# A change to a kernel

A Trainium2 kernel in raw Bass for eight cores. Each change is traced through the code before it is run; then its result is given, and at the end why.

## The inputs

From the reference program:

~~~python
D_MODEL = 1024
BATCH = 8
SEQ = 4096
DEPTH = 1
MIX_WIDTH = D_MODEL
ATT_HEAD_DIM = 64
ATT_HEADS = (MIX_WIDTH // 2) // ATT_HEAD_DIM
ATT_KV_HEADS = max(1, ATT_HEADS // 4)
ATT_GROUP = ATT_HEADS // ATT_KV_HEADS
ATT_SCALE = ATT_HEAD_DIM ** -0.5
WINDOW = 128
BLOCK = WINDOW
N_BUCKETS = 32
MAX_DISTANCE = 128
HG_DK = 128
HG_DV = 128
HG_HEADS = (MIX_WIDTH // 2) // HG_DV
CHUNK = 64
N_EXPERTS = 32
TOP_K = 4
D_FF = D_MODEL
SWIGLU_LIMIT = 7.0
SWIGLU_ALPHA = 1.702
EPS = 1e-5
ATT_Q = ATT_HEADS * ATT_HEAD_DIM
ATT_KV = ATT_KV_HEADS * ATT_HEAD_DIM
HG_K = HG_HEADS * HG_DK
HG_V = HG_HEADS * HG_DV
OUT_IN = ATT_Q + HG_V
IN_SIZES = (ATT_Q, ATT_KV, ATT_KV, HG_K, HG_K, HG_V, HG_V)
IN_COLS = sum(IN_SIZES)
IN_SPLITS = tuple(sum(IN_SIZES[:j + 1]) for j in range(len(IN_SIZES) - 1))
kernel_name = 'hymba_swa_sink_hgrn2_moe_adaln'
def setup_inputs(seed: int = 0) -> dict:
    key = jax.random.key(seed)
    ks = jax.random.split(key, 24)
    f32 = jnp.float32
    L = DEPTH
    def nrm(k, shape, scale):
        return scale * jax.random.normal(k, shape, f32)
    return {
        'x': nrm(ks[0], (BATCH, SEQ, D_MODEL), 1.0),
        'c': nrm(ks[1], (BATCH, D_MODEL), 1.0),
        'w_ada': nrm(ks[2], (L, D_MODEL, 6 * D_MODEL), 0.5 * D_MODEL ** -0.5),
        'b_ada': nrm(ks[3], (L, 6 * D_MODEL), 0.02),
        'g_mix': 1.0 + nrm(ks[4], (L, D_MODEL), 0.02),
        'w_in': nrm(ks[5], (L, D_MODEL, IN_COLS), D_MODEL ** -0.5),
        'b_in': nrm(ks[6], (L, IN_COLS), 0.02),
        'attn_sinks': nrm(ks[7], (L, ATT_HEADS), 0.5),
        'rel_bias': nrm(ks[8], (N_BUCKETS, ATT_HEADS), 0.5),
        'hg_lb': nrm(ks[9], (L + 1, HG_K), 1.0),
        'hg_norm_w': 1.0 + nrm(ks[10], (L, HG_DV), 0.02),
        'w_out': nrm(ks[11], (L, OUT_IN, D_MODEL), OUT_IN ** -0.5),
        'b_out': nrm(ks[12], (L, D_MODEL), 0.02),
        'g_ffn': 1.0 + nrm(ks[13], (L, D_MODEL), 0.02),
        'w_router': nrm(ks[14], (L, D_MODEL, N_EXPERTS), D_MODEL ** -0.5),
        'b_router': nrm(ks[15], (L, N_EXPERTS), 0.01),
        'w_gate_up': nrm(ks[16], (L, N_EXPERTS, D_MODEL, 2 * D_FF), D_MODEL ** -0.5),
        'b_gate_up': nrm(ks[17], (L, N_EXPERTS, 2 * D_FF), 0.02),
        'w_down': nrm(ks[18], (L, N_EXPERTS, D_FF, D_MODEL), D_FF ** -0.5),
        'b_down': nrm(ks[19], (L, N_EXPERTS, D_MODEL), 0.02),
        'g_final': 1.0 + nrm(ks[20], (D_MODEL,), 0.02),
    }
~~~

## The kernel

This version passes the check below. Parts that the changes do not touch are left out, as marked.

~~~python
import contextlib
import math
import numpy as np
import concourse.bass as bass
import concourse.mybir as mybir
from concourse.bass_utils import run_bass_kernel_spmd
F32 = mybir.dt.float32
BF16 = mybir.dt.bfloat16
AF = mybir.ActivationFunctionType
ALU = mybir.AluOpType
AX = mybir.AxisListType
D = 1024
NE = 32
EPS = 1e-5
ATT_SCALE = 64 ** -0.5
IN_COLS = 2816
NEG = -30000.0
PV_C, PV_GMIX, PV_GFFN, PV_BADA, PV_BIN, PV_BQ, PV_LB, PV_NW, PV_SINK, PV_BGU = 0, 8, 16, 24, 72, 94, 98, 106, 107, 111
NPV = PV_BGU + 512
TT = 256
STRIDE = 4096 + TT
NS = TT // 128
MAXT = 4 * 4096 // TT + NE // 2
HHALF = D // 2
I32 = mybir.dt.int32
U32 = mybir.dt.uint32
class _Op:
    __slots__ = ("stream", "fn", "dma", "deps", "sig", "tok", "after", "ns", "lat", "act_set", "n", "path")
OP_NS = {"pe": 230, "act": 620, "dve": 700, "pool": 1270, "sp": 80}
LAT_NS = {"pe": 250, "act": 180, "dve": 120, "pool": 180, "sp": 0}
class Sched:
    STREAMS = ("pe", "act", "dve", "pool", "sp")
    def __init__(self):
        self.ops = {s: [] for s in self.STREAMS}
        self.last_write = {}
        self.readers = {}
        self.dma_counts = {}
        self.last_dma = {}
        self.recorded = []
    def add(self, stream, fn, r=(), w=(), dma=None, ns=None, lat=None, act_set=None):
        op = _Op()
        op.ns = ns if ns is not None else (950 if stream == "pool" and dma else OP_NS[stream])
        op.lat = lat if lat is not None else (4000 if dma else LAT_NS[stream])
        op.act_set, op.n = act_set, len(self.recorded)
        self.recorded.append(op)
        op.stream, op.fn, op.dma, op.sig, op.tok = stream, fn, dma is not None, False, None
        pr = [x for x in r if x.startswith("pb")]
        if pr:
# ... lines 49 to 51 left out
        for x in r:
            d = self.last_write.get(x)
            if d is not None:
                deps[id(d)] = (d, True)
        for x in w:
            d = self.last_write.get(x)
            if d is not None and id(d) not in deps:
                deps[id(d)] = (d, False)
            for rd in self.readers.get(x, ()):
# ... lines 61 to 63 left out
        op.after = [d for d, raw in deps.values()]
# ... lines 65 to 101 left out
        free = {s: 0 for s in self.STREAMS}
# ... lines 103 to 149 left out
    def emit(self, nc, es, tag):
        for s in self.STREAMS:
            c = 0
            for op in self.ops[s]:
                if not op.dma and op.sig:
                    c += 1
                    op.tok = (("eng", s), c)
        keys = [("eng", s) for s in self.STREAMS] + [("dma", k) for k in self.dma_counts]
        sems = {}
        for k in keys:
            sems[k] = es.enter_context(nc.semaphore("%s_%s_%s" % (tag, k[0], k[1])))
        with nc.Block() as block:
            sched = self
            def run_stream(s, eng):
                waited = {}
                for op in sched.ops[s]:
                    need = {}
                    for d in op.deps:
                        k, v = d.tok
                        if k[0] == "dma" and k[1].startswith("T:"):
                            v = sched.dma_counts[k[1]]
                        if need.get(k, 0) < v:
                            need[k] = v
                    for k, v in need.items():
                        if waited.get(k, 0) < v:
                            eng.wait_ge(sems[k], v)
                            waited[k] = v
                    ins = op.fn(eng)
                    if op.dma:
                        ins.then_inc(sems[op.tok[0]], 16)
                    elif op.sig:
                        ins.then_inc(sems[op.tok[0]], 1)
                if s == "sp":
                    for k, c in sched.dma_counts.items():
                        if waited.get(("dma", k), 0) < c:
                            eng.wait_ge(sems[("dma", k)], c)
            @block.tensor
            def _(e):
                run_stream("pe", e)
            @block.scalar
            def _(e):
                run_stream("act", e)
            @block.vector
            def _(e):
                run_stream("dve", e)
            @block.gpsimd
            def _(e):
                run_stream("pool", e)
            @block.sync
            def _(e):
                run_stream("sp", e)
def moe(nc, keep, gt2bc, AB, pv, identb, cnt, w_gu, w_dn, hs, ys):
    with contextlib.ExitStack() as es:
        def sb(name, shape, dt=F32):
            return es.enter_context(nc.sbuf_tensor(name, list(shape), dt))
        def sem(name):
            return keep.enter_context(nc.semaphore("m_" + name))
        NW = 3
        WG = [sb("WG%d" % i, [128, 8, 2 * D], BF16) for i in range(NW)]
        WD = [sb("WD%d" % i, [128, 8, D], BF16) for i in range(NW)]
        hrow = sb("hrow", [128, NS, D], BF16)
        hTm = sb("hTm", [128, 8, TT], BF16)
        aTm = sb("aTm", [128, 8, TT], BF16)
        GB = sb("GB", [128, 2, TT])
        UB = sb("UB", [128, 3, TT])
        SB_ = sb("SB", [128, 2, TT])
        XB = sb("XB", [128, 2, TT])
        Y = sb("Y", [128, NS, D])
        ZT = sb("ZT", [128, HHALF], BF16)
        PG = [es.enter_context(nc.psum_tensor("pg%d" % i, [128, 512], F32)) for i in range(2)]
        PT = [es.enter_context(nc.psum_tensor("pt%d" % i, [128, 4, TT], BF16)) for i in range(2)]
        PD = [es.enter_context(nc.psum_tensor("pd%d" % i, [128, 512], F32)) for i in range(2 * NS)]
        zr, hld, hfree, hTr, tr_, gur, guf, gr, sgr, dv, actr, dr, yr, yst, wf = [
            sem(n) for n in ("zr", "hld", "hfree", "hTr", "tr", "gur", "guf", "gr", "sgr", "dv", "actr", "dr", "yr", "yst", "wf")]
        wl, wd, fl = [[sem("%s%d" % (n, i)) for i in range(NW)] for n in ("wl", "wd", "fl")]
        def take(e, s, n=1):
            e.wait_ge(s, n).then_inc(s, -n)
        def free(e, v):
            h = v.val
            if isinstance(h, bass.RegisterHandles):
                h = h.handles[0]
            e.free_register(h)
        def each_tile(e, regs, ex, body):
            for reg, c in zip(regs, (NE + ex, 2 * NE + ex)):
                e.reg_load(reg, cnt[0:1, c:c + 1])
            with e.If_ne(regs[0], 0):
                with e.Fori(0, regs[0]) as i:
                    body(NS)
                free(e, i)
            e.end_ifs()
            with e.If_ne(regs[1], 0):
                body(1)
            e.end_ifs()
        def counts(e):
            return e.alloc_register("nfull"), e.alloc_register("nhalf")
        with nc.Block() as block:
            @block.sync
            def _(e):
                regs = counts(e)
                n = e.alloc_register("nrows")
                row = e.alloc_register("row")
                frow = e.alloc_register("frow")
                def rows_at(reg, w, act):
                    v = e.snap(reg, min_val=0, max_val=NE * STRIDE - w)
                    for hsj, c0, c1 in hs:
                        act(hsj[bass.DynSlice(v, w), :], c0, c1)
                    vc = e.get_value_cache()
                    free(e, vc.lookup(v * HHALF))
                    free(e, vc.lookup(v * HHALF * 2))
                    free(e, v)
                def fill(ex):
                    e.reg_load(n, cnt[0:1, ex:ex + 1])
                    e.reg_add(frow, n, ex * STRIDE)
                    rows_at(frow, 128, lambda ap, c0, c1: e.dma_start(out=ap, in_=ZT[:, :]).then_inc(fl[ex % NW], 16))
                def load(ns):
                    take(e, hfree)
                    rows_at(row, ns * 128, lambda ap, c0, c1: e.dma_start(
                        out=hrow[:, 0:ns, c0:c1], in_=ap.rearrange("(s p) c -> p s c", p=128)).then_inc(hld, 16))
                    e.reg_add(row, row, ns * 128)
                e.wait_ge(zr, 1)
                for ex in range(NW):
                    fill(ex)
                for ex in range(NE):
                    e.wait_ge(fl[ex % NW], 32 * (ex // NW + 1))
                    e.reg_mov(row, ex * STRIDE)
                    each_tile(e, regs, ex, load)
                    if ex + NW < NE:
                        fill(ex + NW)
                take(e, hfree)
                for hsj, c0, c1 in hs:
                    e.dma_start(out=hrow[:, 0, c0:c1], in_=hsj[0:128, :]).then_inc(hld, 16)
            def transposes(e):
                take(e, hld, 32)
                for sub in range(NS):
                    for kc in range(8):
                        ins = e.transpose(out=PT[kc // 4][:, kc % 4, sub * 128:(sub + 1) * 128], in_=hrow[:, sub, kc * 128:(kc + 1) * 128], identity=identb[:, :])
                ins.then_inc(tr_, 1)
            @block.tensor
            def _(e):
                regs = counts(e)
                e.wait_ge(zr, 1)
                transposes(e)
                for ex in range(NE):
                    W, WDs = WG[ex % NW], WD[ex % NW]
                    def body(ns):
                        w = ns * 128
                        take(e, hTr)
                        for c in range(8):
                            take(e, guf)
                            for gu in range(2):
                                for kc in range(8):
                                    ins = e.matmul(PG[c % 2][:, gu * w:(gu + 1) * w], lhsT=W[:, kc, c * 256 + gu:c * 256 + 256:2], rhs=hTm[:, kc, 0:w],
                                                   start=(kc == 0), stop=(kc == 7))
                            ins.then_inc(gur, 1)
                        transposes(e)
                        for kc in range(8):
                            take(e, actr)
                            for sub in range(ns):
                                for dh in range(2):
                                    ins = e.matmul(PD[sub * 2 + dh][:, :], lhsT=aTm[:, kc, sub * 128:(sub + 1) * 128],
                                                   rhs=WDs[:, kc, dh * 512:(dh + 1) * 512], start=(kc == 0), stop=(kc == 7))
                        ins.then_inc(dr, 1)
                    e.wait_ge(wl[ex % NW], 64 * (ex // NW + 1))
                    e.wait_ge(wd[ex % NW], 32 * (ex // NW + 1))
                    each_tile(e, regs, ex, body)
            def evict_T(e):
                take(e, tr_)
                for kc in range(8):
                    ins = e.activation(out=hTm[:, kc, :], in_=PT[kc // 4][:, kc % 4, :], func=AF.Identity,
                                       scale=AB[:, 16 + kc:17 + kc], bias=AB[:, 24 + kc:25 + kc])
                ins.then_inc(hTr, 1)
                e.sem_inc(hfree, 1)
            @block.scalar
            def _(e):
                regs = counts(e)
                row = e.alloc_register("yrow")
                e.reg_mov(row, 0)
                e.sem_inc(hfree, 1)
                evict_T(e)
                def body(ns):
                    w = ns * 128
                    for c in range(8):
                        take(e, gr)
                        e.activation(out=SB_[:, c % 2, 0:w], in_=GB[:, c % 2, 0:w], func=AF.Sigmoid, scale=1.702).then_inc(sgr, 1)
                    evict_T(e)
                    take(e, yr)
                    v = e.snap(row, min_val=0, max_val=MAXT * TT - w)
                    e.dma_start(out=ys[bass.DynSlice(v, w), :].rearrange("(s p) c -> p s c", p=128), in_=Y[:, 0:ns, :]).then_inc(yst, 16)
                    vc = e.get_value_cache()
                    free(e, vc.lookup(v * D))
                    free(e, vc.lookup(v * D * 4))
                    free(e, v)
                    e.reg_add(row, row, w)
                for ex in range(NE):
                    each_tile(e, regs, ex, body)
                e.wait_ge(yst, 16)
            @block.vector
            def _(e):
                regs = counts(e)
                e.sem_inc(guf, 2)
                e.sem_inc(yst, 16)
                for ex in range(NE):
                    def body(ns):
                        w = ns * 128
                        def mul_sig(c):
                            take(e, sgr)
                            e.tensor_tensor(out=XB[:, c % 2, 0:w], in0=GB[:, c % 2, 0:w], in1=SB_[:, c % 2, 0:w], op=ALU.mult).then_inc(dv, 1)
                        def act_out(c):
                            take(e, dv)
                            e.scalar_tensor_tensor(out=aTm[:, c, 0:w], in0=UB[:, c % 3, 0:w], scalar=8.0, in1=XB[:, c % 2, 0:w],
                                                   op0=ALU.min, op1=ALU.mult).then_inc(actr, 1)
                        for c in range(8):
                            bc = PV_BGU + ex * 16 + c * 2
                            if c >= 2:
                                act_out(c - 2)
                            take(e, gur)
                            e.tensor_scalar(GB[:, c % 2, 0:w], PG[c % 2][:, 0:w], pv[:, bc:bc + 1], 7.0, op0=ALU.add, op1=ALU.min).then_inc(gr, 1)
                            e.tensor_scalar(UB[:, c % 3, 0:w], PG[c % 2][:, w:2 * w], pv[:, bc + 1:bc + 2], -6.0, op0=ALU.add, op1=ALU.max).then_inc(guf, 1)
                            if c >= 1:
                                mul_sig(c - 1)
                        mul_sig(7)
                        act_out(6)
                        act_out(7)
                        take(e, yst, 16)
                        take(e, dr)
                        for sub in range(ns):
                            for dh in range(2):
                                ins = e.tensor_tensor(out=Y[:, sub, dh * 512:(dh + 1) * 512], in0=PD[sub * 2 + dh][:, :],
                                                      in1=gt2bc[:, dh * 512:(dh + 1) * 512], op=ALU.mult)
                        ins.then_inc(yr, 1)
                    each_tile(e, regs, ex, body)
                    e.sem_inc(wf, 1)
            @block.gpsimd
            def _(e):
                def load_w(ex):
                    b = ex % NW
                    for q in range(4):
                        e.dma_start(out=WG[b][:, 2 * q:2 * q + 2, :],
                                    in_=w_gu[ex, q * 256:(q + 1) * 256, :].rearrange("(k p) n -> p k n", p=128)).then_inc(wl[b], 16)
                    for q in range(2):
                        e.dma_start(out=WD[b][:, 4 * q:4 * q + 4, :],
                                    in_=w_dn[ex, q * 512:(q + 1) * 512, :].rearrange("(k p) n -> p k n", p=128)).then_inc(wd[b], 16)
                e.memset(hrow[:, 1, :], 0.0)
                e.memset(ZT[:, :], 0.0).then_inc(zr, 1)
                for ex in range(NE):
                    if ex >= NW:
                        e.wait_ge(wf, ex - NW + 1)
                    load_w(ex)
def final(nc, keep, acc, ys, gfin, W4a, IDa, POSa, adj, iota_e, out, SEQ):
    S = Sched()
    NB = 5
    NG = 5
    NT = SEQ // 128
    with contextlib.ExitStack() as es:
        def sb(name, shape, dt=F32):
            return es.enter_context(nc.sbuf_tensor(name, list(shape), dt))
        XF = sb("XF", [128, NB, D])
        G = sb("G", [128, NG * 4, D])
        OF = sb("OF", [128, 2, D])
        SQ = sb("SQf", [128, D], BF16)
        gfbc = sb("gfbc", [128, D])
        st = sb("st", [128, 3 * NB])
        OH = sb("OHf", [128, 4 * (NT - 1), NE])
        PF = sb("PF", [128, NT, 4])
        PI = sb("PI", [128, NT, 4], I32)
        S.add("sp", lambda e: e.dma_start(out=gfbc[:, :], in_=gfin.partition_broadcast(128)), w=["gf"], dma="gf")
        def rows_of(t0, t1):
            n4 = 4 * (t1 - t0)
            oh = OH[:, 0:n4, :]
            ida, pf, pi, pos = [a[:, t0:t1, :].rearrange("p t k -> p (t k)") for a in (IDa, PF, PI, POSa)]
            pin = ["PI%d" % t for t in range(t0, t1)]
            S.add("dve", lambda e: e.tensor_tensor(out=oh, in0=iota_e.unsqueeze(1).to_broadcast([128, n4, NE]),
                                                   in1=ida.unsqueeze(2).to_broadcast([128, n4, NE]), op=ALU.is_equal), w=["OH"])
            S.add("dve", lambda e: e.tensor_tensor(out=oh, in0=oh, in1=adj[:, :].unsqueeze(1).to_broadcast([128, n4, NE]), op=ALU.mult),
                  r=["OH"], w=["OH"])
            S.add("dve", lambda e: e.tensor_reduce(out=pf, in_=oh, axis=AX.X, op=ALU.add), r=["OH"], w=["PF"])
            S.add("dve", lambda e: e.tensor_tensor(out=pi, in0=pf, in1=pos, op=ALU.add), r=["PF"], w=pin)
        def load(t):
            b = t % NB
            S.add("sp", lambda e: e.dma_start(out=XF[:, b, :], in_=acc[t * 128:(t + 1) * 128, :]), w=["X%d" % b], dma="x%d" % b)
        def gather(t):
            for k in range(4):
                gk = (t % NG) * 4 + k
                S.add("pool", lambda e, k=k, gk=gk: e.indirect_dma_start(out=G[:, gk, :], out_offset=None, in_=ys,
                                                                         in_offset=bass.IndirectOffsetOnAxis(ap=PI[:, t, k:k + 1], axis=0)),
                      r=["PI%d" % t], w=["G%d" % gk], dma="g%d" % gk)
        def combine(t):
            b = t % NB
            ss, rs, rstd = st[:, 3 * b:3 * b + 1], st[:, 3 * b + 1:3 * b + 2], st[:, 3 * b + 2:3 * b + 3]
            for k in range(4):
                gk = (t % NG) * 4 + k
                S.add("dve", lambda e, k=k, gk=gk: e.scalar_tensor_tensor(out=XF[:, b, :], in0=G[:, gk, :], scalar=W4a[:, t, k:k + 1],
                                                                          in1=XF[:, b, :], op0=ALU.mult, op1=ALU.add),
                      r=["G%d" % gk, "X%d" % b], w=["X%d" % b])
            S.add("act", lambda e: e.activation(out=SQ[:, :], in_=XF[:, b, :], func=AF.Square, accum_out=ss), r=["X%d" % b], w=["SQ", "ss%d" % b])
            S.add("act", lambda e: e.activation(out=rs, in_=ss, func=AF.Ln, scale=1.0 / D, bias=EPS), r=["ss%d" % b], w=["rs%d" % b])
            S.add("act", lambda e: e.activation(out=rstd, in_=rs, func=AF.Exp, scale=-0.5), r=["rs%d" % b], w=["rt%d" % b])
        def finish(t):
            b, o = t % NB, t % 2
            rstd = st[:, 3 * b + 2:3 * b + 3]
            S.add("dve", lambda e: e.scalar_tensor_tensor(out=OF[:, o, :], in0=XF[:, b, :], scalar=rstd, in1=gfbc[:, :], op0=ALU.mult, op1=ALU.mult),
                  r=["X%d" % b, "rt%d" % b, "gf"], w=["O%d" % o])
            S.add("act", lambda e: e.dma_start(out=out[t * 128:(t + 1) * 128, :], in_=OF[:, o, :]), r=["O%d" % o], w=["out%d" % t], dma="o%d" % o)
        rows_of(0, 1)
        rows_of(1, NT)
        for t in range(min(NB, NT)):
            load(t)
        for t in range(min(NG, NT)):
            gather(t)
        for t in range(NT):
            combine(t)
            if t + NG < NT:
                gather(t + NG)
            if t >= 1:
                finish(t - 1)
                if t - 1 + NB < NT:
                    load(t - 1 + NB)
        finish(NT - 1)
        S.emit(nc, keep, "f")
def build(SEQ=4096):
    nc = bass.Bass("TRN2", target_bir_lowering=False)
    NGRP = SEQ // 1024
    def din(name, shape):
        return nc.dram_tensor(name, list(shape), F32, kind="ExternalInput").ap()
# ... lines 474 to 482 left out
    cst = din("cst", [128, 640])
    cst2 = din("cst2", [128, 256])
    w_out = din("w_out", [D, D])
    w_router = din("w_router", [D, NE])
    brt = din("brt", [1, NE])
    w_gu = din("w_gu", [NE, D, 2 * D])
    w_dn = din("w_dn", [NE, D, D])
    b_dn = din("b_dn", [NE, D])
    gfin = din("gfin", [1, D])
    out = nc.dram_tensor("out", [SEQ, D], F32, kind="ExternalOutput").ap()
    scr = nc.dram_tensor("scr", [8, 2, 129 * 255], F32, kind="Internal").ap()
    hs = [(nc.dram_tensor("hs%d" % j, [NE * STRIDE, HHALF], BF16, kind="Internal").ap(), j * HHALF, (j + 1) * HHALF) for j in range(2)]
    ys = nc.dram_tensor("ys", [MAXT * TT, D], F32, kind="Internal").ap()
    acc = nc.dram_tensor("acc", [SEQ, D], F32, kind="Internal").ap()
    S = Sched()
    lane_stack = []
    def A(stream, fn, r=(), w=(), dma=None, **kw):
        if lane_stack:
            lane_stack[-1].append((stream, fn, tuple(r), tuple(w), dma, kw))
        else:
            S.add(stream, fn, r=r, w=w, dma=dma, **kw)
    def record(*calls):
        lane_stack.append([])
        for f, *args in calls:
            f(*args)
        return lane_stack.pop()
    def weave(*lanes):
        lanes = [ln for ln in lanes if ln]
        pos = [0] * len(lanes)
        while True:
            live = [i for i in range(len(lanes)) if pos[i] < len(lanes[i])]
            if not live:
                break
            i = min(live, key=lambda j: pos[j] / len(lanes[j]))
            stream, fn, r, w, dm, kw = lanes[i][pos[i]]
            A(stream, fn, r=r, w=w, dma=dm, **kw)
            pos[i] += 1
    with contextlib.ExitStack() as keep, contextlib.ExitStack() as es:
        def sbk(name, shape, dt=F32):
            return keep.enter_context(nc.sbuf_tensor(name, list(shape), dt))
        def sb(name, shape, dt=F32):
            return es.enter_context(nc.sbuf_tensor(name, list(shape), dt))
        def psum(name, shape, dt=F32):
            return es.enter_context(nc.psum_tensor(name, list(shape), dt))
        NTOK = SEQ // 128
        NSL = SEQ // 512
        gt2bc = sbk("gt2bc", [128, D])
        pv = sbk("pv", [128, NPV])
        identb = sbk("identb", [128, 128], BF16)
        cnt = sbk("cnt", [1, 3 * NE], I32)
        W4a = sbk("W4a", [128, NTOK, 4])
        IDa = sbk("IDa", [128, NTOK, 4])
        POSa = sbk("POSa", [128, NTOK, 4])
        cst2t = sbk("cst2t", [128, 256])
        adj = sbk("adj", [128, NE])
        AB = sbk("AB", [128, 32])
        x1 = sb("x1", [128, 2, D])
        x3 = sb("x3", [128, 4, D])
        xn = sb("xn", [128, 2, D], BF16)
        hT = sb("hT", [128, 8, 512], BF16)
        hx = sb("hx", [128, 2, D], BF16)
        RING = 4
        ring = sb("ring", [128, RING, 8, 256], BF16)
        Wd = sb("Wd", [128, 8, D], BF16)
        HG = sb("HG", [128, 12, 512])
        G2 = sb("G2", [128, 9, 512])
        AT = sb("AT", [128, 2, 512])
        den = sb("den", [128, 2, 256])
        PTb = sb("PTb", [128, 4, 512], BF16)
        BS = sb("BS", [128, 7, 512], BF16)
        XSb = sb("XSb", [128, 4, 512], BF16)
        E = sb("E", [128, 2, 8, 128])
# ... lines 555 to 575 left out
        KDT = sb("KDT", [128, 4, 128], BF16)
        state = sb("state", [128, 4, 128])
        ST = sb("ST", [128, 7, 128])
        statebf = sb("statebf", [128, 4, 128], BF16)
        SBF = sb("SBF", [128, 7, 128], BF16)
        comb = sb("comb", [128, 2, NE])
        CT = sb("CT", [32, 128])
# ... lines 583 to 585 left out
        PB = [psum("pb%d" % i, [128, 512]) for i in range(7)]
        PBh = psum("pbh", [128, 1024], BF16)
        N0, N1, S0, AV, G0, G1, R0 = range(7)
        def pbn(i):
            return "pb%d" % i
        lbd, lb, oml, esink = sm[:, 8:12], sm[:, 12:16], sm[:, 16:20], sm[:, 20:24]
        def rings(n):
            c = [0]
            def nxt():
                c[0] += 1
                return (c[0] - 1) % n
            return nxt
# ... lines 598 to 600 left out
        DQ0, E0, EB0, BC0, EK0, OS0 = 0, 2, 4, 6, 7, 8
        def dma(eng, out_, in_, r=(), w=(), key=None, **kw):
            A(eng, lambda e: e.dma_start(out=out_, in_=in_), r=r, w=w, dma=key, **kw)
        def v3(ap, c=4):
            return ap.rearrange("p (c q) -> p c q", c=c)
        def lowp(fn):
            def g(e):
                with nc.allow_low_precision("sum of masked terms with one non-zero, or small integers"):
                    return fn(e)
            return g
        def hg(i):
            return HG[:, i, :]
        def g2(i):
            return G2[:, i, :]
        HGN = ["hg%d" % i for i in range(12)]
# ... lines 616 to 725 left out
        def stats(xt, xres, junk, jres, col, tag):
            c0 = sm[:, col:col + 1]
            A("act", lambda e: e.activation(out=junk, in_=xt, func=AF.Square, accum_out=c0), r=xres, w=jres + ["ss" + tag], ns=1250)
            A("act", lambda e: e.activation(out=c0, in_=c0, func=AF.Ln, scale=1.0 / D, bias=EPS), r=["ss" + tag], w=["ss" + tag], ns=200, act_set="ex")
            A("act", lambda e: e.activation(out=c0, in_=c0, func=AF.Exp, scale=-0.5), r=["ss" + tag], w=["ss" + tag], ns=200, act_set="ex")
            return c0
        def load_w(blk):
            k = w_next()
            dma("pool", ring[:, k, :, :], w_in[:, blk * 256:(blk + 1) * 256].rearrange("(kc p) n -> p kc n", p=128), w=["ring%d" % k], key="ring%d" % k, lat=6000)
            return k
        def fm(k, c0, pb):
            for kc in range(8):
                A("pe", lambda e, kc=kc: e.matmul(PB[pb][:, :], lhsT=ring[:, k, kc, c0:c0 + 128], rhs=hT[:, kc, :], start=(kc == 0), stop=(kc == 7)),
                  r=["ring%d" % k] + ["hT%d" % t for t in range(2)], w=[pbn(pb)])
        def nbank():
            return (N0, N1)[nb_next()]
        def gbank():
            return (G0, G1)[gb_next()]
# ... lines 744 to 815 left out
        def attention(s):
            p = s % 2
            for i in range(4):
# ... lines 819 to 837 left out
                for hf in range(2):
# ... lines 839 to 860 left out
                    A("dve", lambda e, d=d, hf=hf, i=i: e.tensor_tensor(out=aT[:, hf * 2:hf * 2 + 2, i * 128:(i + 1) * 128], in0=v3(PB[AV][:, 0:256], 2),
                                                                       in1=v3(den[:, d, :], 2), op=ALU.mult),
                      r=[pbn(AV), "den%d" % d], w=["aT"], ns=420)
        def halves(ap, BL):
            q = ap.rearrange("p (n j) -> p n j", j=BL)
            return q[:, :, BL // 2:BL], q[:, :, 0:BL // 2]
        def hgrn(s, h):
            p = s % 2
            slot = h
            QF, GS, SG = hg(slot), hg(4 + slot), hg(8 + slot)
# ... lines 871 to 968 left out
        def outproj(s):
            for i in range(4):
                t = s * 4 + i
                dma("sp", x3[:, i, :], x[t * 128:(t + 1) * 128, :], w=["x3_%d" % i], key="xb%d" % i)
                for dh in range(2):
                    pb = nbank()
                    mms = [(aT[:, c, i * 128:(i + 1) * 128], Wd[:, c, dh * 512:(dh + 1) * 512], ["aT", "Wd0"]) for c in range(4)]
                    mms += [(mTh[:, h, i * 128:(i + 1) * 128], Wd[:, 4 + h, dh * 512:(dh + 1) * 512], ["mTh%d" % h, "Wd1"]) for h in range(4)]
                    mms += [(onesb[0:1, :], rows[0:1, dh * 512:(dh + 1) * 512], ["onesb", "rows0"])]
                    for n_, (l_, r_, res) in enumerate(mms):
                        A("pe", lambda e, l_=l_, r_=r_, pb=pb, st_=(n_ == 0), sp_=(n_ == len(mms) - 1): e.matmul(PB[pb][:, :], lhsT=l_, rhs=r_, start=st_, stop=sp_),
                          r=res, w=[pbn(pb)])
                    A("dve", lambda e, pb=pb, dh=dh, i=i: e.tensor_tensor(out=x3[:, i, dh * 512:(dh + 1) * 512], in0=PB[pb][:, :],
                                                                       in1=x3[:, i, dh * 512:(dh + 1) * 512], op=ALU.add),
                      r=[pbn(pb), "x3_%d" % i], w=["x3_%d" % i])
        LG, M8, NM, SMC, EX = rt[:, 0:32], rt[:, 32:40], rt[:, 40:41], rt[:, 41:42], rt[:, 44:48]
        OH, OW, RK = rt[:, 64:192], rt[:, 192:320], rt[:, 320:352]
        I8, POSI = iu[:, 0:8], iu[:, 8:12]
        iota_e, ebase = cst2t[:, 128:160], cst2t[:, 160:192]
        def ke(ap):
            return ap.rearrange("p (k e) -> p k e", k=4)
        def ek(ap):
            return ap.rearrange("p (k e) -> p e k", k=4)
        def overk(ap):
            return ap.unsqueeze(1).to_broadcast([128, 4, NE])
        def overe(ap):
            return ap.unsqueeze(2).to_broadcast([128, 4, NE])
        def router(t):
            i = t % 4
            xt, xr = x3[:, i, :], "x3_%d" % i
            b = t % 2
            hxn = "hx%d" % b
            cb, cbn = comb[:, b, :], "comb%d" % b
            W4, IF4, POS = W4a[:, t, :], IDa[:, t, :], POSa[:, t, :]
            for q in range(2):
# ... lines 1004 to 1007 left out
                A("act", lambda e, q=q: e.copy(out=xT[:, q * 4:(q + 1) * 4, :], in_=v3(PB[R0][:, :])), r=[pbn(R0)], w=["xT%d" % q])
            rstd = stats(xt, [xr], hx[:, b, :], [hxn], 26 + b, "r%d" % b)
            A("act", lambda e: e.activation(out=hx[:, b, :], in_=xt, func=AF.Copy, scale=rstd), r=[xr, "ssr%d" % b], w=[hxn], ns=1150)
            for kc in range(8):
                A("pe", lambda e, kc=kc: e.matmul(PB[R0][:, 0:NE], lhsT=xT[:, kc, :], rhs=wr[:, kc, :], start=(kc == 0), stop=(kc == 7)),
                  r=["xT%d" % (kc // 4), "wr"], w=[pbn(R0)], ns=250)
            A("dve", lambda e: e.scalar_tensor_tensor(out=LG, in0=PB[R0][:, 0:NE], scalar=rstd, in1=brbc[:, :], op0=ALU.mult, op1=ALU.add),
              r=[pbn(R0), "brbc", "ssr%d" % b], w=["LG"], ns=200)
            A("dve", lambda e: e.max(out=M8, in_=LG), r=["LG"], w=["M8"], ns=200)
            A("dve", lambda e: e.max_index(out=I8, in_max=M8, in_values=LG), r=["LG", "M8"], w=["I8"], ns=280)
            A("dve", lambda e: e.tensor_scalar(NM, M8[:, 0:1], -1.0, None, op0=ALU.mult), r=["M8"], w=["NM"], ns=140)
            A("act", lambda e: e.activation(out=EX, in_=M8[:, 0:4], func=AF.Exp, bias=NM), r=["M8", "NM"], w=["EX"], ns=250, act_set="ex")
            A("dve", lambda e: e.tensor_copy(out=IF4, in_=I8[:, 0:4]), r=["I8"], w=["IF4"], ns=170)
            A("dve", lambda e: e.tensor_tensor(out=ke(OH), in0=overk(iota_e), in1=overe(IF4), op=ALU.is_equal), r=["IF4", "cst2"], w=["OH"], ns=290)
            A("dve", lowp(lambda e: e.tensor_reduce(out=selb[:, 0, :], in_=ek(OH), axis=AX.X, op=ALU.add)), r=["OH"], w=["sel"], ns=380)
            A("pe", lambda e: e.matmul(PB[R0][:, 0:NE], lhsT=utri[:, :], rhs=selb[:, 0, :], start=True, stop=False), r=["utri", "sel"], w=[pbn(R0)], ns=100)
            A("pe", lambda e: e.matmul(PB[R0][:, 0:NE], lhsT=onesb[:, :], rhs=selb[:, 1, :], start=False, stop=True), r=["onesb", "selsum"], w=[pbn(R0)], ns=100)
            A("dve", lambda e: e.tensor_tensor(out=RK, in0=PB[R0][:, 0:NE], in1=ebase, op=ALU.add), r=[pbn(R0), "cst2"], w=["RK"], ns=190)
            A("dve", lowp(lambda e: e.tensor_tensor(out=selb[:, 1, :], in0=selb[:, 1, :], in1=selb[:, 0, :], op=ALU.add)), r=["sel", "selsum"], w=["selsum"], ns=170)
            A("dve", lambda e: e.tensor_tensor(out=ke(OW), in0=ke(OH), in1=overk(RK), op=ALU.mult), r=["OH", "RK"], w=["OW"], ns=290)
            A("dve", lambda e: e.tensor_reduce(out=POS, in_=ke(OW), axis=AX.X, op=ALU.add), r=["OW"], w=["POS"], ns=290)
            A("dve", lambda e: e.tensor_copy(out=POSI, in_=POS), r=["POS"], w=["POSI"], ns=250)
            A("dve", lambda e: e.reduce_sum(out=SMC, in_=EX, axis=AX.X), r=["EX"], w=["SMC"], ns=150)
            A("dve", lambda e: e.reciprocal(out=SMC, in_=SMC), r=["SMC"], w=["SMC"], ns=160)
            A("dve", lambda e: e.tensor_scalar(W4, EX, SMC, None, op0=ALU.mult), r=["EX", "SMC"], w=["W4"], ns=230)
            A("dve", lambda e: e.tensor_tensor(out=ke(OW), in0=ke(OH), in1=overe(W4), op=ALU.mult), r=["OH", "W4"], w=["OW"], ns=330)
            A("dve", lambda e: e.tensor_reduce(out=cb, in_=ek(OW), axis=AX.X, op=ALU.add), r=["OW"], w=[cbn], ns=370)
            for k in range(4):
                for hsj, c0, c1 in hs:
                    A("pool", lambda e, k=k, hsj=hsj, c0=c0, c1=c1: e.indirect_dma_start(
                        out=hsj, out_offset=bass.IndirectOffsetOnAxis(ap=POSI[:, k:k + 1], axis=0), in_=hx[:, b, c0:c1], in_offset=None),
                      r=[hxn, "POSI"], w=["hs_%d_%d_%d" % (t, k, c0)], dma="hx%d" % b, ns=1150)
            A("pe", lambda e: e.transpose(out=PB[R0][0:32, 0:128], in_=cb, identity=ident32[:, :]), r=[cbn, "id32"], w=[pbn(R0)], ns=250)
            A("act", lambda e: e.copy(out=CT[:, :], in_=PB[R0][0:32, 0:128]), r=[pbn(R0)], w=["CT"], ns=300)
            for dh in range(2):
                A("pe", lambda e, dh=dh: e.matmul(PB[R0][:, :], lhsT=CT[:, :], rhs=bdn[:, dh * 512:(dh + 1) * 512], start=True, stop=True),
                  r=["CT", "bdn"], w=[pbn(R0)], ns=1000)
                A("dve", lambda e, dh=dh: e.tensor_tensor(out=xt[:, dh * 512:(dh + 1) * 512], in0=PB[R0][:, :], in1=xt[:, dh * 512:(dh + 1) * 512], op=ALU.add),
                  r=[pbn(R0), xr], w=[xr])
            dma("sp", acc[t * 128:(t + 1) * 128, :], xt, r=[xr], w=["acc%d" % t], key="ac%d" % i)
        def routers(s):
            for i in range(4):
                router(s * 4 + i)
        def zeros(s):
            nz = (MAXT - 4 * SEQ // TT) // NSL
            for j in range(4 * SEQ // TT + s * nz, 4 * SEQ // TT + (s + 1) * nz):
                for q in range(NS):
                    dma("sp", ys[j * TT + q * 128:j * TT + (q + 1) * 128, :].rearrange("p (a c) -> p a c", c=128),
                        zt[:, :].unsqueeze(1).to_broadcast([128, 8, 128]), r=["zt"], key="T:zy")
        def heads(s):
            for h in range(4):
                hgrn(s, h)
# ... lines 1060 to 1065 left out
            if s + 1 < NSL:
                lane_i += [(norm_in, s + 1), (qkv, s + 1), (inproj, s + 1, 0)]
            lane_r = [(zeros, s)]
            if s > 0:
                lane_r += [(routers, s - 1)]
            weave(record((heads, s)), record(*lane_i), record(*lane_r))
            outproj(s)
        routers(NSL - 1)
        A("pe", lambda e: e.matmul(PB[R0][:, 0:NE], lhsT=onesb[:, :], rhs=selb[:, 1, :], start=True, stop=True), r=["onesb", "selsum"], w=[pbn(R0)])
        CN, NB, NH, NT, CU = [x1[:, 1, j * NE:(j + 1) * NE] for j in range(5)]
        q3 = x1[:, 0, :].rearrange("p (e j) -> p e j", j=32)
        A("dve", lambda e: e.tensor_copy(out=CN, in_=PB[R0][:, 0:NE]), r=[pbn(R0)], w=["x1_1"])
        A("dve", lambda e: e.tensor_tensor(out=q3, in0=CN.unsqueeze(2).to_broadcast([128, NE, 32]),
                                           in1=cst2t[:, 192:224].unsqueeze(1).to_broadcast([128, NE, 32]), op=ALU.is_gt),
          r=["x1_1", "cst2"], w=["x1_0"])
        A("dve", lambda e: e.tensor_reduce(out=NT, in_=q3, axis=AX.X, op=ALU.add), r=["x1_0"], w=["x1_1"])
        A("dve", lambda e: e.tensor_reduce(out=NB, in_=q3[:, :, 1:32:2], axis=AX.X, op=ALU.add), r=["x1_0"], w=["x1_1"])
        A("dve", lambda e: e.scalar_tensor_tensor(out=NH, in0=NB, scalar=-2.0, in1=NT, op0=ALU.mult, op1=ALU.add), r=["x1_1"], w=["x1_1"])
        A("dve", lambda e: e.tensor_copy(out=cnt[:, :], in_=x1[0:1, 1, 0:3 * NE]), r=["x1_1"], w=["cnt"])
        A("dve", lambda e: e.tensor_tensor_scan(out=CU, data0=onesf[:, 0:NE], data1=NT, initial=0.0, op0=ALU.mult, op1=ALU.add),
          r=["x1_1", "onesf"], w=["x1_1"])
        A("dve", lambda e: e.tensor_tensor(out=CU, in0=CU, in1=NT, op=ALU.subtract), r=["x1_1"], w=["x1_1"])
        A("dve", lambda e: e.scalar_tensor_tensor(out=adj[:, :], in0=CU, scalar=128.0, in1=ebase, op0=ALU.mult, op1=ALU.subtract),
          r=["x1_1", "cst2"], w=["adj"])
        S.order(2600)
        S.emit(nc, keep, "a")
        es.close()
        moe(nc, keep, gt2bc, AB, pv, identb, cnt, w_gu, w_dn, hs, ys)
        final(nc, keep, acc, ys, gfin, W4a, IDa, POSa, adj, iota_e, out, SEQ)
    return nc
def _t5_bucket(dist):
    n = np.maximum(dist, 0)
    nf = np.maximum(n, 1).astype(np.float32)
    large = 16 + (np.log(nf / np.float32(16)) / np.float32(math.log(128 / 16)) * np.float32(16)).astype(np.int32)
    large = np.minimum(large, 31)
    return np.where(n < 16, n, large)
def _static_tables():
    oh = np.zeros((32, 2, 255), np.float32)
    neg = np.zeros((8, 2, 255), np.float32)
    for u in range(255):
        if u <= 127:
            oh[_t5_bucket(np.array(u)), 1, u] = 1.0
            neg[:, 0, u] = NEG
        else:
            oh[_t5_bucket(np.array(u - 127)), 0, u] = 1.0
            neg[:, 1, u] = NEG
    cst = np.zeros((128, 640), np.float32)
    cst[:, 0:128] = np.eye(128, dtype=np.float32)
    s = np.arange(128)[:, None]
    t = np.arange(128)[None, :]
    cst[:, 128:256] = ((s // 8 == t // 8) & (t >= s)).astype(np.float32)
    for li, BL in enumerate((16, 32, 64)):
        cst[:, 256 + li * 128:384 + li * 128] = ((s // BL == t // BL) & (t % BL >= BL // 2) & (s % BL < BL // 2)).astype(np.float32)
    cst2 = np.zeros((128, 256), np.float32)
    cst2[:, 0:128] = (s < t).astype(np.float32)
    cst2[:, 128:160] = np.arange(32, dtype=np.float32)
    cst2[:, 160:192] = np.arange(32, dtype=np.float32) * STRIDE
    cst2[:, 192:224] = 128 * np.arange(32, dtype=np.float32)
    return oh.reshape(32, 510), neg.reshape(8, 510), cst, cst2
def _pack_pvec(b, c, g_mix, b_ada, b_in, g_ffn, hg_lb, hg_norm_w, attn_sinks, b_gate_up):
    pvv = np.zeros((128, NPV), np.float32)
    pvv[:, PV_C:PV_C + 8] = c[b].reshape(8, 128).T
    pvv[:, PV_GMIX:PV_GMIX + 8] = g_mix[0].reshape(8, 128).T
    pvv[:, PV_GFFN:PV_GFFN + 8] = g_ffn[0].reshape(8, 128).T
    pvv[:, PV_BADA:PV_BADA + 48] = b_ada[0].reshape(48, 128).T
    pvv[:, PV_BIN:PV_BIN + 22] = b_in[0].reshape(22, 128).T
    bq = b_in[0][0:512].reshape(8, 64)
    for cc in range(4):
        pvv[0:64, PV_BQ + cc] = bq[cc]
        pvv[64:128, PV_BQ + cc] = bq[4 + cc]
    pvv[:, PV_LB:PV_LB + 8] = hg_lb.reshape(2, 4, 128).transpose(2, 0, 1).reshape(128, 8)
    pvv[:, PV_NW] = hg_norm_w[0]
    pvv[0:64, PV_SINK:PV_SINK + 4] = attn_sinks[0][None, 0:4]
    pvv[64:128, PV_SINK:PV_SINK + 4] = attn_sinks[0][None, 4:8]
    pvv[:, PV_BGU:PV_BGU + 512] = b_gate_up[0].reshape(32, 8, 128, 2).transpose(2, 0, 1, 3).reshape(128, 512)
    return pvv
_NC_CACHE = {}
def run(inputs, SEQ=4096, cores=8):
    f = lambda a: np.ascontiguousarray(np.asarray(a, dtype=np.float32))
    x = f(inputs["x"])
    oh, neg, cst, cst2 = _static_tables()
    b_in = f(inputs["b_in"])
    rowsin = np.zeros((2, D), np.float32)
    rowsin[0] = f(inputs["b_out"])[0]
    rowsin[1, 0:128] = b_in[0][640:768]
    rowsin[1, 128:640] = b_in[0][1792:2304]
    cols = [hd * 64 + np.arange(64) for c in range(4) for hd in (c, 4 + c)] + [np.arange(512, 768), np.arange(1792, 2304)]
    for p in range(2):
        cols += [base + p * 256 + np.arange(256) for base in (768, 2304, 1280)]
    w_in = np.ascontiguousarray(f(inputs["w_in"])[0][:, np.concatenate(cols)])
    shared = dict(
        w_ada=f(inputs["w_ada"])[0], w_in=w_in, bada=f(inputs["b_ada"]), rowsin=rowsin, relb=f(inputs["rel_bias"]), ohb=oh, negb=neg, cst=cst, cst2=cst2,
        w_out=f(inputs["w_out"])[0], w_router=f(inputs["w_router"])[0], brt=f(inputs["b_router"]).reshape(1, NE),
        w_gu=f(inputs["w_gate_up"])[0], w_dn=f(inputs["w_down"])[0], b_dn=f(inputs["b_down"])[0], gfin=f(inputs["g_final"]).reshape(1, D))
    in_maps = []
    for b in range(cores):
        m = dict(shared)
        m["x"] = np.ascontiguousarray(x[b, :SEQ])
        m["pvec"] = _pack_pvec(b, f(inputs["c"]), f(inputs["g_mix"]), f(inputs["b_ada"]), b_in, f(inputs["g_ffn"]), f(inputs["hg_lb"]),
                               f(inputs["hg_norm_w"]), f(inputs["attn_sinks"]), f(inputs["b_gate_up"]))
# ... lines 1166 to 1170 left out
def kernel(**inputs):
    res = run(inputs, SEQ=4096, cores=8)
    return np.stack([np.asarray(r["out"], dtype=np.float32) for r in res.results], axis=0)
~~~

## The check

Each version is built for the chip and then run in the instruction-level simulator with its race detector on. The run must end, and the outputs must be finite and agree with the reference within bounds. A version can fail by a data race, a semaphore race, a deadlock, NaN or inf, wrong values, a read of memory that it has not written, or a refusal by the build. The simulator fills memory that was never written with NaN and refuses most reads of bytes that still belong to an earlier tile.

## Change 1, to the kernel above

~~~diff
--- before.py
+++ after.py
@@ -18,10 +18,9 @@
 PV_C, PV_GMIX, PV_GFFN, PV_BADA, PV_BIN, PV_BQ, PV_LB, PV_NW, PV_SINK, PV_BGU = 0, 8, 16, 24, 72, 94, 98, 106, 107, 111
 NPV = PV_BGU + 512
 TT = 256
-STRIDE = 4096 + TT
+STRIDE = 4096
 NS = TT // 128
 MAXT = 4 * 4096 // TT + NE // 2
-HHALF = D // 2
 I32 = mybir.dt.int32
 U32 = mybir.dt.uint32
 class _Op:
@@ -198,7 +197,7 @@
             @block.sync
             def _(e):
                 run_stream("sp", e)
-def moe(nc, keep, gt2bc, AB, pv, identb, cnt, w_gu, w_dn, hs, ys):
+def moe(nc, keep, gt2bc, AB, pv, identb, cnt, pad, w_gu, w_dn, hs, ys):
     with contextlib.ExitStack() as es:
         def sb(name, shape, dt=F32):
             return es.enter_context(nc.sbuf_tensor(name, list(shape), dt))
@@ -215,7 +214,7 @@
         SB_ = sb("SB", [128, 2, TT])
         XB = sb("XB", [128, 2, TT])
         Y = sb("Y", [128, NS, D])
-        ZT = sb("ZT", [128, HHALF], BF16)
+        ZT = sb("ZT", [128, D], BF16)
         PG = [es.enter_context(nc.psum_tensor("pg%d" % i, [128, 512], F32)) for i in range(2)]
         PT = [es.enter_context(nc.psum_tensor("pt%d" % i, [128, 4, TT], BF16)) for i in range(2)]
         PD = [es.enter_context(nc.psum_tensor("pd%d" % i, [128, 512], F32)) for i in range(2 * NS)]
@@ -246,40 +245,26 @@
             @block.sync
             def _(e):
                 regs = counts(e)
-                n = e.alloc_register("nrows")
                 row = e.alloc_register("row")
-                frow = e.alloc_register("frow")
-                def rows_at(reg, w, act):
-                    v = e.snap(reg, min_val=0, max_val=NE * STRIDE - w)
-                    for hsj, c0, c1 in hs:
-                        act(hsj[bass.DynSlice(v, w), :], c0, c1)
+                def load(ns):
+                    w = ns * 128
+                    take(e, hfree)
+                    v = e.snap(row, min_val=0, max_val=NE * STRIDE - w)
+                    e.dma_start(out=hrow[:, 0:ns, :], in_=hs[bass.DynSlice(v, w), :].rearrange("(s p) c -> p s c", p=128)).then_inc(hld, 16)
                     vc = e.get_value_cache()
-                    free(e, vc.lookup(v * HHALF))
-                    free(e, vc.lookup(v * HHALF * 2))
+                    free(e, vc.lookup(v * D))
+                    free(e, vc.lookup(v * D * 2))
                     free(e, v)
-                def fill(ex):
-                    e.reg_load(n, cnt[0:1, ex:ex + 1])
-                    e.reg_add(frow, n, ex * STRIDE)
-                    rows_at(frow, 128, lambda ap, c0, c1: e.dma_start(out=ap, in_=ZT[:, :]).then_inc(fl[ex % NW], 16))
-                def load(ns):
-                    take(e, hfree)
-                    rows_at(row, ns * 128, lambda ap, c0, c1: e.dma_start(
-                        out=hrow[:, 0:ns, c0:c1], in_=ap.rearrange("(s p) c -> p s c", p=128)).then_inc(hld, 16))
-                    e.reg_add(row, row, ns * 128)
+                    e.reg_add(row, row, w)
                 e.wait_ge(zr, 1)
-                for ex in range(NW):
-                    fill(ex)
                 for ex in range(NE):
-                    e.wait_ge(fl[ex % NW], 32 * (ex // NW + 1))
+                    e.wait_ge(fl[ex % NW], 16 * (ex // NW + 1))
                     e.reg_mov(row, ex * STRIDE)
                     each_tile(e, regs, ex, load)
-                    if ex + NW < NE:
-                        fill(ex + NW)
                 take(e, hfree)
-                for hsj, c0, c1 in hs:
-                    e.dma_start(out=hrow[:, 0, c0:c1], in_=hsj[0:128, :]).then_inc(hld, 16)
+                e.dma_start(out=hrow[:, 0, :], in_=hs[0:128, :]).then_inc(hld, 16)
             def transposes(e):
-                take(e, hld, 32)
+                take(e, hld, 16)
                 for sub in range(NS):
                     for kc in range(8):
                         ins = e.transpose(out=PT[kc // 4][:, kc % 4, sub * 128:(sub + 1) * 128], in_=hrow[:, sub, kc * 128:(kc + 1) * 128], identity=identb[:, :])
@@ -391,10 +376,16 @@
                                     in_=w_dn[ex, q * 512:(q + 1) * 512, :].rearrange("(k p) n -> p k n", p=128)).then_inc(wd[b], 16)
                 e.memset(hrow[:, 1, :], 0.0)
                 e.memset(ZT[:, :], 0.0).then_inc(zr, 1)
+                def fill(ex):
+                    e.indirect_dma_start(out=hs, out_offset=bass.IndirectOffsetOnAxis(ap=pad[:, ex:ex + 1], axis=0),
+                                         in_=ZT[:, :], in_offset=None).then_inc(fl[ex % NW], 16)
+                fill(0)
                 for ex in range(NE):
                     if ex >= NW:
                         e.wait_ge(wf, ex - NW + 1)
                     load_w(ex)
+                    if ex + 1 < NE:
+                        fill(ex + 1)
 def final(nc, keep, acc, ys, gfin, W4a, IDa, POSa, adj, iota_e, out, SEQ):
     S = Sched()
     NB = 5
@@ -491,7 +482,7 @@
     gfin = din("gfin", [1, D])
     out = nc.dram_tensor("out", [SEQ, D], F32, kind="ExternalOutput").ap()
     scr = nc.dram_tensor("scr", [8, 2, 129 * 255], F32, kind="Internal").ap()
-    hs = [(nc.dram_tensor("hs%d" % j, [NE * STRIDE, HHALF], BF16, kind="Internal").ap(), j * HHALF, (j + 1) * HHALF) for j in range(2)]
+    hs = nc.dram_tensor("hs", [NE * STRIDE, D], BF16, kind="Internal").ap()
     ys = nc.dram_tensor("ys", [MAXT * TT, D], F32, kind="Internal").ap()
     acc = nc.dram_tensor("acc", [SEQ, D], F32, kind="Internal").ap()
     S = Sched()
@@ -536,6 +527,7 @@
         cst2t = sbk("cst2t", [128, 256])
         adj = sbk("adj", [128, NE])
         AB = sbk("AB", [128, 32])
+        pad = sbk("pad", [128, NE], I32)
         x1 = sb("x1", [128, 2, D])
         x3 = sb("x3", [128, 4, D])
         xn = sb("xn", [128, 2, D], BF16)
@@ -1033,10 +1025,9 @@
             A("dve", lambda e: e.tensor_tensor(out=ke(OW), in0=ke(OH), in1=overe(W4), op=ALU.mult), r=["OH", "W4"], w=["OW"], ns=330)
             A("dve", lambda e: e.tensor_reduce(out=cb, in_=ek(OW), axis=AX.X, op=ALU.add), r=["OW"], w=[cbn], ns=370)
             for k in range(4):
-                for hsj, c0, c1 in hs:
-                    A("pool", lambda e, k=k, hsj=hsj, c0=c0, c1=c1: e.indirect_dma_start(
-                        out=hsj, out_offset=bass.IndirectOffsetOnAxis(ap=POSI[:, k:k + 1], axis=0), in_=hx[:, b, c0:c1], in_offset=None),
-                      r=[hxn, "POSI"], w=["hs_%d_%d_%d" % (t, k, c0)], dma="hx%d" % b, ns=1150)
+                A("pool", lambda e, k=k: e.indirect_dma_start(
+                    out=hs, out_offset=bass.IndirectOffsetOnAxis(ap=POSI[:, k:k + 1], axis=0), in_=hx[:, b, :], in_offset=None),
+                  r=[hxn, "POSI"], w=["hs_%d_%d" % (t, k)], dma="hx%d" % b, ns=1150)
             A("pe", lambda e: e.transpose(out=PB[R0][0:32, 0:128], in_=cb, identity=ident32[:, :]), r=[cbn, "id32"], w=[pbn(R0)], ns=250)
             A("act", lambda e: e.copy(out=CT[:, :], in_=PB[R0][0:32, 0:128]), r=[pbn(R0)], w=["CT"], ns=300)
             for dh in range(2):
@@ -1072,7 +1063,8 @@
             outproj(s)
         routers(NSL - 1)
         A("pe", lambda e: e.matmul(PB[R0][:, 0:NE], lhsT=onesb[:, :], rhs=selb[:, 1, :], start=True, stop=True), r=["onesb", "selsum"], w=[pbn(R0)])
-        CN, NB, NH, NT, CU = [x1[:, 1, j * NE:(j + 1) * NE] for j in range(5)]
+        CN, NB, NH, NT, CU, P0, P1 = [x1[:, 1, j * NE:(j + 1) * NE] for j in range(7)]
+        prow, spare = cst2t[:, 224:225], x1[:, 1, 7 * NE:7 * NE + 1]
         q3 = x1[:, 0, :].rearrange("p (e j) -> p e j", j=32)
         A("dve", lambda e: e.tensor_copy(out=CN, in_=PB[R0][:, 0:NE]), r=[pbn(R0)], w=["x1_1"])
         A("dve", lambda e: e.tensor_tensor(out=q3, in0=CN.unsqueeze(2).to_broadcast([128, NE, 32]),
@@ -1087,10 +1079,19 @@
         A("dve", lambda e: e.tensor_tensor(out=CU, in0=CU, in1=NT, op=ALU.subtract), r=["x1_1"], w=["x1_1"])
         A("dve", lambda e: e.scalar_tensor_tensor(out=adj[:, :], in0=CU, scalar=128.0, in1=ebase, op0=ALU.mult, op1=ALU.subtract),
           r=["x1_1", "cst2"], w=["adj"])
+        A("dve", lambda e: e.tensor_scalar(P1, CN, 4096.0, 4096.0, op0=ALU.is_lt, op1=ALU.mult), r=["x1_1"], w=["x1_1"])
+        A("dve", lambda e: e.scalar_tensor_tensor(out=P1, in0=P1, scalar=-1.0, in1=ebase, op0=ALU.add, op1=ALU.add), r=["x1_1", "cst2"], w=["x1_1"])
+        A("dve", lambda e: e.tensor_reduce(out=spare, in_=P1, axis=AX.X, op=ALU.max), r=["x1_1"], w=["x1_1"])
+        A("dve", lambda e: e.tensor_scalar(P0, CN, prow, None, op0=ALU.add), r=["x1_1", "cst2"], w=["x1_1"])
+        A("dve", lambda e: e.tensor_scalar(P1, P0, 4096.0, None, op0=ALU.is_lt), r=["x1_1"], w=["x1_1"])
+        A("dve", lambda e: e.tensor_tensor(out=P0, in0=P0, in1=ebase, op=ALU.add), r=["x1_1", "cst2"], w=["x1_1"])
+        A("dve", lambda e: e.tensor_scalar(P0, P0, spare, None, op0=ALU.subtract), r=["x1_1"], w=["x1_1"])
+        A("dve", lambda e: e.tensor_tensor(out=P0, in0=P0, in1=P1, op=ALU.mult), r=["x1_1"], w=["x1_1"])
+        A("dve", lambda e: e.tensor_scalar(pad[:, :], P0, spare, None, op0=ALU.add), r=["x1_1"], w=["pad"])
         S.order(2600)
         S.emit(nc, keep, "a")
         es.close()
-        moe(nc, keep, gt2bc, AB, pv, identb, cnt, w_gu, w_dn, hs, ys)
+        moe(nc, keep, gt2bc, AB, pv, identb, cnt, pad, w_gu, w_dn, hs, ys)
         final(nc, keep, acc, ys, gfin, W4a, IDa, POSa, adj, iota_e, out, SEQ)
     return nc
 def _t5_bucket(dist):
@@ -1120,6 +1121,7 @@
     cst2[:, 0:128] = (s < t).astype(np.float32)
     cst2[:, 128:160] = np.arange(32, dtype=np.float32)
     cst2[:, 160:192] = np.arange(32, dtype=np.float32) * STRIDE
+    cst2[:, 224] = np.arange(128, dtype=np.float32)
     cst2[:, 192:224] = 128 * np.arange(32, dtype=np.float32)
     return oh.reshape(32, 510), neg.reshape(8, 510), cst, cst2
 def _pack_pvec(b, c, g_mix, b_ada, b_in, g_ffn, hg_lb, hg_norm_w, attn_sinks, b_gate_up):
~~~

### Trace

1. The diff, in order.
   - `STRIDE` goes from 4352 to 4096, and `HHALF` goes.
   - `moe` takes `pad`.
   - `ZT` becomes [128, 1024] bf16.
   - On sync, `fill`, `frow`, `nrows` and `rows_at` go. `load` issues one DMA for a full row, and the `fl` threshold is 16 per fill.
   - The closing extra load is one DMA.
   - `transposes` takes 16 from `hld`.
   - On gpsimd, `fill(ex)` is now an indirect scatter from `ZT` through `pad`. `fill(0)` follows the memsets and `fill(ex + 1)` follows each `load_w(ex)`.
   - `hs` is one DRAM tensor, and `pad` is a kept [128, 32] int32 tile.
   - The router scatters drop from 8 to 4.
   - New DVE ops compute `spare` and `pad`. `cst2` gains column 224.

2. Does the smaller stride hold an expert? Top-4 experts are distinct per token, so an expert gets at most 4096 rows, at positions ex*4096 to ex*4096+4095. The largest index is 131071, exact in fp32. `adj` subtracts the same `ebase`, so the `ys` row is still CU*128 + rank. This is consistent.

3. Are the pad indices right? With count 500 and `prow` 127, P0 = 627 and P1 = 1, so pad = 627 + ebase - spare + spare. With expert 31 not full, `spare` is 31*4096+4095. A count of 4000 with `prow` 100 gives P1 = 0 and index `spare`, where only zeros go. That row can hold a token only if the expert is full, and the `is_lt` test excludes full ones. Not every expert can be full with 4 per token. Loads cover ceil(count/128)*128 rows, at most count + 127, which the fill reaches. Intermediates stay under 2^24 in magnitude.

4. Are the new names written before use? `P0` and `P1` use columns 160 to 223 of `x1[:, 1]`, and `spare` is column 224. CN at columns 0 to 31 stays intact. `cst2t` has 256 columns; 192:224 and 224 are disjoint, and `cst2` is read under its name. Each DVE step names `x1_1`, a read-after-write that `add` turns into a dependency; its filtering lines are partly left out. `pad` lies in `keep`, so `es.close()` does not release it. It is 128 bytes per partition, and `ZT` grows by 1 KiB, a small growth.

5. Does the router scatter lose an order? Four DMAs read `hx[:, b, :]`, each names `hxn` and `POSI`, and they write unique `hs_t_k`. The next writer of `hx` still gets those readers. A full 1024-element row matches `hs`. No fault there.

6. Do the load counts match? First load: `take(e, hfree)` consumes the initial 1, and one DMA raises `hld` by 16. `transposes` takes 16, `evict_T` raises `hfree`, and the next load follows. Middle tiles repeat this. At the end, the extra load supplies the last `transposes`. One `hrow` load is in flight at a time. Rows 0 to 127 of `hs` are covered by expert 0's tokens plus its pad. The value-cache frees use D and 2*D, matching the new row width and bytes.

7. What went with the removed fills? Sync previously ran `e.wait_ge(zr, 1)` before any fill, so its DMA read `ZT` only after the memset completed. Sync still waits on `zr`, but no longer reads `ZT`. The new reader is on gpsimd:
   `e.memset(ZT[:, :], 0.0).then_inc(zr, 1)`
   `fill(0)`
   with `in_=ZT[:, :]`. Does anything wait between them? `fill` holds only `indirect_dma_start`, with no wait on `zr`, and `load_w(0)` has not begun. The first Pool wait is on `wf`, at ex = 3, after fills 0 to 3 are issued.

8. Could Pool's program order be enough? The Trainium skill's GPSIMD page says completion gates only what waits on the semaphore. Each Q7 core proceeds after its own share, while others may still be writing. The descriptors come from a pair of cores, whereas the memset of 128 partitions is spread over eight. The SDMA engines then read all 128 partitions of `ZT`. So the partitions of `ZT` have no order against that read. The kernel's own practice agrees: DVE writes `XB` with `.then_inc(dv, 1)` and the same DVE runs `take(e, dv)` before reading it. The suspicion holds: write and read of the same 2 KiB per partition, unordered. Because nothing else intervenes, `fill(0)` is the exposed case on every schedule.

9. Is each `fl` wait met by one fill only? Sync waits `fl[0] >= 16` for expert 0. Pool issues fill(0), load_w(0), fill(1), load_w(1), fill(2), load_w(2), fill(3). For ex = 2 the guard `if ex >= NW` is false, so fill(3) has no wait. fill(0) and fill(3) both raise `fl[0]`, and the value 16 may mix increments of both. The DMA page warns of exactly this for two transfers sharing a semaphore. Later, fill(4) follows `wf >= 1`. Expert 0's last `dr` comes after `transposes` took the first load of a later expert, which sync issued after its wait for fill(1). Pairs (1,4), (2,5) and onward are therefore ordered; only (0,3) is open.

10. Do fills collide with `hs` loads on sync? fill(ex+1) writes expert ex+1's rows beyond its count, while sync reads ex's rows. With 4096-row regions these are disjoint, apart from `spare`, which ordinary counts near 512 never select. An address-exact detector has nothing here; how it bounds an indirect write is not printed.

11. Can the changed waits deadlock? fill(ex+1) is behind `wf >= ex - 2`. Sync needs fill(ex+1) after expert ex's tiles, and the counts for expert ex-3 and earlier are already reached. There is no cycle.

12. Weighing. The missing order between the `ZT` memset and `fill(0)`'s read comes first and does not depend on counts. The shared `fl[0]` of fills 0 and 3 is a second fault, a semaphore race met later. Index arithmetic, shapes and space close. The forecast is a data race on `ZT`, with the semaphore race as the main alternative.

Verdict before the run: it fails with a data race (chance of passing: 12 in 100).

### Result

The version failed with a data race.

~~~text
RaceCondition: Single-core race (core 0)
READ(ZT) without proper synchronization with prior op WRITE(ZT) which is Pool instruction #606, but this READ is only synchronized with Pool instructions through #604. The current op is SDMA packets on SWDGE queue 0 (qPoolDynamic) engines 0,1,2,3,4,5,6,7,8,9,10,11,12,13,14,15 (#217 on engine 0).
Prior Instruction I-36809 :  PL Memset out=[dt.bfloat16@ZT_set:[[1024, 128], [1, 1024]]] mode=Const constant=0  update:S[m_zr]++1
Current Instruction I-36811 :  PL DMACopy out=[dt.bfloat16@hs_set:[[1024, 131072], [1, 1024]]] in=[dt.bfloat16@ZT_set:[[1024, 128], [1, 1024]], dt.int32@pad_set:[[32, 128], [1, 1]], R[Pool_last_index]] queue=qPoolDynamic mode=Copy oob_is_err=True cce_op=AluOpType.bypass single_packet=False ant_dge_precooked=False  update:S[m_fl0]+=16
~~~

## Trying a fix

Steps 7 and 8 found it: the memset, Pool instruction #606, writes `ZT`; `fill(0)` reads it while synchronized with Pool only through #604. Pool must wait on `zr`. Step 9's shared `fl[0]` needs a Pool wait for the earlier fill on that semaphore.

~~~diff
--- before.py
+++ after.py
@@ -377,5 +377,8 @@
                 e.memset(hrow[:, 1, :], 0.0)
                 e.memset(ZT[:, :], 0.0).then_inc(zr, 1)
+                e.wait_ge(zr, 1)
                 def fill(ex):
+                    if ex >= NW:
+                        e.wait_ge(fl[ex % NW], 16 * (ex // NW))
                     e.indirect_dma_start(out=hs, out_offset=bass.IndirectOffsetOnAxis(ap=pad[:, ex:ex + 1], axis=0),
                                          in_=ZT[:, :], in_offset=None).then_inc(fl[ex % NW], 16)
~~~

The wait on `zr` orders every fill after the memset. With the second wait, fill(3) adds to `fl[0]` only after fill(0)'s 16 have arrived, and each later fill follows its predecessor likewise. Both waits count work already issued, so no cycle appears. The open risk is `hs`: the message prints the scatter over all 131072 rows, and a detector that takes that range would report fill(1) against the loads of expert 0, although the rows are disjoint. Chance of passing: 76 in 100.

The patched version passed the check.

The run confirms that the race on `ZT` is gone and that the exact-range worry about `hs` raised no report; the patched version was not run on a chip. The patch cures the fault. The `fl` wait, which no run tested alone, makes Pool stand until fill(ex-3) has landed. `load_w` is another place to mend: behind an empty expert 0, nothing orders the writes of `load_w(0)` and `load_w(3)` to `WG[0]`.

## Why change 1 failed

The deciding rule is the Trainium skill's, in its GPSIMD reference: completion gates whatever waits on the semaphore, and does not hold back the next Pool instruction. Before the change the fills were issued by sync behind its own `e.wait_ge(zr, 1)`. Whether the DMA engines could fetch stale `ZT` bytes on a chip was not run.

The trace in hindsight. The forecast was right; steps 7 and 8 decided it by asking which wait left with the sync-side fill and finding Pool's order insufficient.

Step 3 is false in a corner: "the `is_lt` test excludes full ones". A full expert still enters the maximum as `ebase` minus 1. With experts 30 and 31 both at 4096, `spare` is 31*4096 - 1 = 126975, the last row of full expert 30, a token row. Not run; the patched version keeps this.

Step 8's argument by Q7 cores was inference. Step 9's second fault, fills 0 and 3 on `fl[0]`, was reported by no run. In the patched version fill(3) is ordered after the increments that sync's wait counts, which makes it safe. Step 9's claim that pairs (1,4), (2,5) and onward are ordered holds only where at least one expert, up to and including the one whose `wf` count is awaited, has a tile. With an empty expert 0, DVE skips the body and raises `wf` without waiting on `dr`, so `wf >= 1` does not show that fill(1) has landed. Not run; the wait inside `fill` closes this for the fills whatever the counts. Step 4 leaned on left-out lines of `add`.

Step 11 is false in a corner: "There is no cycle". Let expert 0 have tiles and experts 1, 2 and 3 none. Expert 0's last `dr` comes after `transposes` takes the next load, which sync issues only after its wait for fill(4). Pool issues fill(4) only after `wf >= 1`, which needs that `dr`, so the engines deadlock. The same holds for any three empty experts in a row behind one with tiles, as long as another expert follows them. Before the change sync issued the fills without a wait on `wf`. Not run; the patched version keeps this cycle.

To carry over. When a DMA moves to the queue of the engine that writes its source, look on that new queue for an explicit drain, or for a wait on the writer's semaphore or on something ordered after the write's completion, since the old engine's wait does not move with it. Count also how many of the moved DMAs can be in flight on one semaphore.
